# A change to a kernel

A Trainium2 kernel in raw Bass. Each change is traced through the code before it is run; then its result is given, and at the end why.

## The inputs

From the reference program:

~~~python
D_MODEL = 1024
BATCH = 1
SEQ = 1024
DEPTH = 2
N_A_LAYERS = DEPTH // 2
N_B_LAYERS = DEPTH - N_A_LAYERS
CONV_WIDTH = 31
N_HEADS = 8
HEAD_DIM = D_MODEL // N_HEADS // 2
V_DIM = 2 * HEAD_DIM
QK_WIDTH = N_HEADS * 2 * HEAD_DIM
V_WIDTH = N_HEADS * V_DIM
D_FF = -(-(8 * D_MODEL) // (3 * 256)) * 256
Q_BLOCK = 128
EPS = 1e-6
kernel_name = "yoco_conformer_diffattn_alibi"
_drawn_inputs = setup_inputs
def setup_inputs(seed: int = 0) -> dict:
    key = jax.random.key(seed)
    ks = iter(jax.random.split(key, 32))
    f32 = jnp.float32
    def nrm(shape, scale):
        return jax.random.normal(next(ks), shape, f32) * scale
    def gain(shape):
        return 1.0 + nrm(shape, 0.02)
    D = D_MODEL
    return {
        "x": nrm((BATCH, SEQ, D), 1.0),
        "conv_norm_g": gain((N_A_LAYERS, D)),
        "pw1_w": nrm((N_A_LAYERS, D, 2 * D), D ** -0.5),
        "pw1_b": nrm((N_A_LAYERS, 2 * D), 0.02),
        "dw_w": nrm((N_A_LAYERS, CONV_WIDTH, D), CONV_WIDTH ** -0.5),
        "dw_b": nrm((N_A_LAYERS, D), 0.02),
        "conv_ln_g": gain((N_A_LAYERS, D)),
        "conv_ln_b": nrm((N_A_LAYERS, D), 0.02),
        "pw2_w": nrm((N_A_LAYERS, D, D), D ** -0.5),
        "pw2_b": nrm((N_A_LAYERS, D), 0.02),
        "kv_norm_g": gain((D,)),
        "w_k": nrm((D, QK_WIDTH), D ** -0.5),
        "w_v": nrm((D, V_WIDTH), D ** -0.5),
        "attn_norm_g": gain((N_B_LAYERS, D)),
        "w_q": nrm((N_B_LAYERS, D, QK_WIDTH), D ** -0.5),
        "lambda_q1": nrm((N_B_LAYERS, HEAD_DIM), 0.1),
        "lambda_k1": nrm((N_B_LAYERS, HEAD_DIM), 0.1),
        "lambda_q2": nrm((N_B_LAYERS, HEAD_DIM), 0.1),
        "lambda_k2": nrm((N_B_LAYERS, HEAD_DIM), 0.1),
        "subln_g": gain((N_B_LAYERS, V_DIM)),
        "w_o": nrm((N_B_LAYERS, V_WIDTH, D), V_WIDTH ** -0.5),
        "ffn_norm_g": gain((DEPTH, D)),
        "ffn_w1": nrm((DEPTH, D, D_FF), D ** -0.5),
        "ffn_w3": nrm((DEPTH, D, D_FF), D ** -0.5),
        "ffn_w2": nrm((DEPTH, D_FF, D), D_FF ** -0.5),
        "final_norm_g": gain((D,)),
    }
def setup_inputs(seed=0):
    import zlib
    import numpy as np
    out = dict(_drawn_inputs(seed))
    spreads = {}
    factors = {'conv_norm_g': 3.462,
     'pw1_b': 2.898,
     'conv_ln_g': 2.968,
     'conv_ln_b': 3.198,
     'kv_norm_g': 4.477,
     'attn_norm_g': 6.401,
     'lambda_k2': 4.003,
     'subln_g': 6.205,
     'ffn_norm_g': 2.88,
     'final_norm_g': 2.812}
    for name, (base, spread) in spreads.items():
        noise = np.random.default_rng([zlib.crc32(name.encode()), seed]).standard_normal(out[name].shape)
        drawn = base * np.exp(spread * noise) if base else spread * noise
        out[name] = __import__('jax').numpy.asarray(drawn.astype(out[name].dtype))
    for name, factor in factors.items():
        out[name] = (out[name] * factor).astype(out[name].dtype)
    return out
~~~

## The kernel

This version passes the check below. Parts that the changes do not touch are left out, as marked.

~~~python
import math
from contextlib import ExitStack
from dataclasses import dataclass
import concourse.bass as bass
from concourse import mybir
F32 = mybir.dt.float32
F32R = mybir.dt.float32r
F16 = mybir.dt.float16
ALU = mybir.AluOpType
ACT = mybir.ActivationFunctionType
AX_X = mybir.AxisListType.X
P = 128
# ... lines 13 to 15 left out
KC = D // P
TB = T // P
F = 2816
FC = F // P
# ... lines 20 to 22 left out
HD = 64
EPS = 1e-6
LAMBDA_INIT = 0.8 - 0.6 * math.exp(-0.3)
QK_SCALE = HD ** -0.5
Q_SHIFT = 2.0 ** -9
MASKED = -65504.0
RING = 4
LA, LB = 0, 1
@dataclass(frozen=True)
class Ffn:
    layer: int
    halves: tuple
    sizes: tuple
    block0: int
    result0: int
    hidden0: int
    plain0: int
    added0: int
    scaled: bool
    tail: bool = False
    @property
    def nh(self):
        return len(self.halves)
    def first(self, g):
        return sum(self.sizes[:g])
    def order(self):
        b = self.block0
        for g, size in enumerate(self.sizes):
            for c in range(size):
                for what in ("w1", "w3"):
                    yield g, what, c, b
                    b += 1
            if self.tail and g == len(self.sizes) - 1:
                return
            for n in range(KC):
                yield g, "w2", n, b
                b += 1
    def blocks(self):
        return sum(2 * s + KC for s in self.sizes) - self.tail * KC
    def results(self):
        return self.blocks() * self.nh
    def result(self, b, i):
        return (b - self.block0) * self.nh + i
    def hidden(self, g, c, i):
        return self.hidden0 + (self.first(g) + c) * self.nh + i
    def plain(self, g, c, i):
        return self.plain0 + (self.first(g) + c) * self.nh + i
    def added(self, g, n, i):
        return self.added0 + (g * KC + n) * self.nh + i
    def last_added(self, n, i):
        return self.added(len(self.sizes) - 1, n, i)
PW1 = 0
PW2A = PW1 + 2 * KC
F0A = Ffn(0, (LA,), (8, 7, 7), PW2A + KC, 5 * KC, 0, 0, 0, True)
PW2B = F0A.block0 + F0A.blocks()
# ... lines 78 to 84 stand in the diff
UNITS = FC - CHUNKS0
PRODUCTS = 7
ALL_PRODUCTS = PRODUCTS * UNITS
USLOTS = 8
HC = KC // 2
A11, S2, A12, S1, S3, S4, A22 = range(PRODUCTS)
E_Q6, E_11, E_U4, E_22, E_U3, E_12, E_21 = range(1, 8)
# ... lines 92 to 98 stand in the diff
EARLY = 2
def ubank(q):
    return UBANKS[q % len(UBANKS)]
def uslot(q):
    return (q + 2 * (TAIL % RING)) % USLOTS
def down_slot(d):
    return uslot(ALL_PRODUCTS - USLOTS + 2 * (d % RING)) // 2
def turn_bank(t):
    return (0, 4, 0, 4, 2, 6, 2, 6)[t]
LATE = KC - 2
CONV_PE = KC - 1
DIAGS = 22
def pair(n, hf):
    return 2 * n + hf if n < LATE else 2 * LATE + 2 * hf + n - LATE
def results_through(b):
    if b < PW2A:
        return 2 * pair(b // 2, LB) + b % 2 + 1
    if b < F0A.block0:
        return 4 * KC + b - PW2A + 1
    if b < PW2B:
        return F0A.result0 + b - F0A.block0 + 1
    if b < F0B.block0:
        return F0A.result0 + F0A.results() + b - PW2B + 1
    if b < ATT0:
        return F0B.result0 + b - F0B.block0 + 1
    return F1.result0 + 2 * (b - F1.block0 + 1)
SUM_LN_A, SUM_F0A, SUM_LN_B, SUM_F0B, SUM_ATT_A, SUM_ATT_B, SUM_F1 = range(7)
ADDED_UP = (SUM_LN_A, SUM_F0A, SUM_LN_B, SUM_F0B, SUM_ATT_A, SUM_ATT_B, SUM_F1)
SUM_MATMULS = (1, 1, 1, 1, 1, 1, 2)
def square(v, k, hf=0):
    return v * KC + k if v < SUM_F1 else v * KC + 2 * k + hf
def sums_through(v, j):
    return sum(SUM_MATMULS[:v]) + j + 1
def squares_added(v, k, hf=0):
    return ADDED_UP.index(v) * (KC - 1) + (k if v < SUM_F1 else 2 * k - 1 + hf)
Y_TURN_AT = {(1, 2): 0, (1, 6): 1, (1, 10): 2, (1, 14): 3, (2, 4): 4, (2, 9): 5}
def y_behind(d):
    return Y_TURN_AT.get((d // FC, d % FC)) if d >= 0 else None
OP_PW1, OP_LN_A, OP_F0A, OP_LN_B, OP_F0B, OP_ATT, OP_F1 = 0, 2, 3, 4, 5, 6, 8
TAPS0 = 16
VEC_BEHIND = 3
CONV_OPS = CW + 1
STEPS = 5
MEAN_LAG = 2
CENTRE_AT, SUM_AT, ROOT_AT, SCALE_AT, SPLIT_AT = 55, 56, 61, 62, 64
ATT_SPLIT_AT, ATT_ROOT_AT = 4, 14
UP_END = F0A.blocks() - KC
FILL = [(1, 1, 1, 1), (2, 1, 1, 0), (2, 2, 1, 0), (2, 2, 1, 0), (2, 1, 2, 1), (2, 2, 2, 1), (3, 2, 2, 1), (4, 2, 2, 1)]
LAST_FILL = [(2, 2, 2, 1), (2, 2, 2, 1), (2, 2, 2, 1), (2, 2, 2, 1), (3, 2, 2, 1), (3, 2, 2, 1), (3, 2, 2, 1),
             (5, 2, 2, 2)]
LAST = HEADS - 1
ORDER = [(0, 2, 1, 3, 4, 5)] + [(0, 1, 2, 3, 4, 5)] * (HEADS - 2) + [(0, 2, 4, 1, 3, 5)]
RESULTS = [(n, LA) for n in range(4)] + [(n, LB) for n in range(4)] + [(n, hf) for n in range(4, KC) for hf in (LA, LB)]
STORED = HEADS - 2
OPERAND_AT = {(LAST - 1, 6): ((0, LA), (1, LA), (2, LA)),
# ... lines 154 to 207 left out
    bank, before, idle, holder = {}, {}, [0, 1, 6], {0: None, 1: None, 6: None}
# ... lines 209 to 236 left out
def trunk(nc, a, out):
    with ExitStack() as ctx:
# ... lines 239 to 280 left out
        g_dram = nc.dram_tensor("g_dram", (FC, 2, P, HT), F32, kind="Internal").ap()
# ... lines 282 to 326 left out
        ps = nc.alloc_psum_tensor("ps", [P, 8, HT], F32)
# ... lines 328 to 384 left out
        t1_ok = sem("t1_ok")
        t3_ok = sem("t3_ok")
# ... lines 387 to 427 left out
        up_mm = sem("up_mm")
        p1_ok = sem("p1_ok")
        u_ev = sem("u_ev")
# ... lines 431 to 463 left out
        def down_size(b):
            for f in (F0A, F0B, F1):
# ... lines 466 to 469 left out
            return HEADS - 1 if WO0 <= b < WO0 + KC else KC
# ... lines 471 to 474 left out
        def step_done(engine, d):
            if d % FC == FC - 1:
                engine.wait_ge(d_res, KC * (d // FC + 1))
            else:
                engine.wait_ge(d_step, d + 1 - d // FC)
        def tiles(u):
            c = CHUNKS0 + 2 * (u // 2)
            return ((c, LA), (c + 1, LB), (c, LB), (c + 1, LA))
        @block.sync
        def _(sp):
# ... lines 485 to 510 left out
            def ffn(f):
                u1 = w1[f.layer].rearrange("(k p) n -> p k n", p=P)
                u3 = w3[f.layer].rearrange("(k p) n -> p k n", p=P)
                u2 = w2[f.layer].rearrange("(k p) n -> p k n", p=P)
                for g, what, c, b in f.order():
                    c0 = f.first(g)
                    if what == "w2":
                        load(b, u2[:, c0:c0 + f.sizes[g], c * P:(c + 1) * P])
                    else:
                        load(b, cols(u1 if what == "w1" else u3, c0 + c))
            up1 = w1[F1.layer].rearrange("(k p) n -> p k n", p=P)
            up3 = w3[F1.layer].rearrange("(k p) n -> p k n", p=P)
            down = w2[F1.layer].rearrange("(k p) (n c) -> k p n c", p=P, c=P)
            def up_load(u):
                if u:
                    sp.wait_ge(u_lo, PRODUCTS * u)
                else:
                    sp.wait_ge(w_lo, TAIL)
                for r in range(2):
                    sp.dma_start(raw[r][:, :, :], cols(up3 if u % 2 else up1, CHUNKS0 + 2 * (u // 2) + r)) \
                        .then_inc(u_in[r], 16)
            def hidden_store(c):
                for hf in F1.halves:
                    sp.wait_ge(g_ok, F1.hidden(0, c, hf) + 1)
                    sp.dma_start(g_dram[c, hf], tmp1[:, hf, 1, :]).then_inc(g_st[hf], 16)
            def unit_store(u, j):
                sp.wait_ge(u_g, 4 * (u // 2) + j + 1)
                c, hf = tiles(u)[j]
                sp.dma_start(g_dram[c, hf], st[:, j, :]).then_inc(g_out[j], 16)
            def down_load(d):
                if d >= 4:
                    sp.wait_ge(dw_lo, d - 3)
                elif d >= 2:
                    sp.wait_ge(up_mm, ALL_PRODUCTS)
                else:
                    sp.wait_ge(u_lo, ALL_PRODUCTS)
                sp.dma_start(draw[d % 4][:, :, :], down[d % FC]).then_inc(dw_in[d % 4], 16)
            def hidden_load(d):
                if d >= 4:
                    sp.wait_ge(dg_lo, d - 3)
                else:
                    sp.wait_ge(up_mm, ALL_PRODUCTS - PRODUCTS + S2 + 1)
                k, (t0, w) = d % FC, PARTS[d // FC]
                hf, c0 = t0 // HT, t0 % HT
                if k < CHUNKS0:
                    sp.wait_ge(g_st[hf], 16 * (k + 1))
                else:
                    u = 2 * ((k - CHUNKS0) // 2)
                    sp.wait_ge(g_out[tiles(u).index((k, hf))], 16 * (u // 2 + 1))
                sp.dma_start(graw[d % 4][:, 0:w], g_dram[k, hf, :, c0:c0 + w]).then_inc(dg_in[d % 4], 16)
            def second_layer():
                blocks = list(F1.order())
                for _, what, c, b in blocks[0:4]:
                    load(b, cols(up1 if what == "w1" else up3, c))
                for i in range(len(blocks)):
# ... lines 566 to 572 stand in the diff
                for u in range(UNITS):
                    if u + 1 < UNITS:
                        up_load(u + 1)
                    else:
                        down_load(0)
                        down_load(1)
                    if u % 2:
                        for j in range(4):
                            if u == UNITS - 1 and j == 3:
                                down_load(2)
                                down_load(3)
                            unit_store(u, j)
                            if u == UNITS - 1 and j < 2:
                                hidden_load(2 * j)
                                hidden_load(2 * j + 1)
                for d in range(4, STEPS_D):
                    down_load(d)
                    hidden_load(d)
                    if d == 8:
                        for j in range(4):
                            sp.wait_ge(g_out[j], 16 * (UNITS // 2))
                        sp.dma_start(grow[:, :], a["final_norm_g"].unsqueeze(0).broadcast_to([P, D])) \
                            .then_inc(grow_in, 16)
                    t = y_behind(d - 8)
                    if t is not None:
                        y_store(t)
            def y_store(t):
                sp.wait_ge(y_ok, t + 1)
                sp.dma_start(out[0, t * P:(t + 1) * P, :], yout[:, t, :]).then_inc(stored, 16)
            for n in range(KC):
                load(PW2A + n, cols(pw2, n))
            ffn(F0A)
            for n in range(KC):
                load(PW2B + n, cols(pw2, n))
            ffn(F0B)
            wq = a["w_q"][0].rearrange("(k p) n -> p k n", p=P)
            wk = a["w_k"].rearrange("(k p) n -> p k n", p=P)
            wv = a["w_v"].rearrange("(k p) n -> p k n", p=P)
            def att_load(h, r):
                if h < HEADS:
                    load(att_block(h, r), (wq, wk, wv)[r][:, :, h * P:(h + 1) * P])
            def store(h):
                sp.wait_ge(o_ev, h + 1)
                sp.dma_start(o_dram[h], flat(orow[:, :, :])).then_inc(o_out, 16)
            def read_back(hf):
                sp.wait_ge(pj_mm, projected_through(LAST, 4 + hf))
                sp.wait_ge(o_out, 16 * STORED)
                for k in range(STORED):
                    sp.dma_start(oback[:, hf, k, :], o_dram[k, :, hf * HT:(hf + 1) * HT]).then_inc(o_in[hf][k], 16)
            wo = a["w_o"][0]
            wo_heads = wo[0:LAST * P, :].rearrange("(k p) n -> p k n", p=P)
            for r in (Q_R, K_R, V_R):
                att_load(0, r)
            att_load(1, Q_R)
            att_load(1, K_R)
            for h in range(HEADS):
                att_load(h + 1, V_R)
                if h == LAST - 1:
                    for n in range(2):
                        load(WO0 + n, cols(wo_heads, n))
# ... lines 633 to 636 left out
                if h == LAST:
                    load(WO0 + 2, cols(wo_heads, 2))
                if h >= LAST - 1:
                    read_back(h - LAST + 1)
            for n in range(3, KC):
                load(WO0 + n, cols(wo_heads, n))
            load(WO0 + KC, wo[LAST * P:HEADS * P, :].rearrange("p (k n) -> p k n", n=P))
# ... lines 644 to 692 left out
        def _(act):
            def squares(v, n, src, ready, value, hf=0):
# ... lines 695 to 697 left out
                if v in ADDED_UP:
# ... lines 699 to 701 left out
                    elif n >= 3:
                        act.wait_ge(acc_ok, squares_added(v, n - 2) if v < SUM_F1 else squares_added(v, n - 1, hf))
                    elif n == 2 and v == SUM_F1:
# ... lines 705 to 713 left out
            def hi(b):
# ... lines 715 to 718 left out
                if ATT0 <= b < WO0:
# ... lines 720 to 722 left out
                if b >= F1.block0 + RING or RING <= b < F1.block0:
                    act.wait_ge(mm, results_through(b - RING))
                elif b >= F1.block0:
# ... lines 726 to 792 left out
            def ln_split(hf, n):
# ... lines 794 to 797 left out
                if hf == LB and n == 0:
                    act.wait_ge(mm, F0A.result0 + UP_END)
# ... lines 800 to 819 left out
            def ffn(f, beside):
                for i, (g, what, c, b) in enumerate(f.order()):
                    if f is not F1:
                        hi(b + 2)
                    elif i:
                        hi(b + 2)
                    beside(i)
                    for j, hf in enumerate(f.halves):
                        h = f.hidden(g, c, j)
                        act_in = tmp1[:, hf, 0, :] if f.nh == 2 else tmp[:, c % 2, :]
                        if what == "w1" and f.scaled:
                            r = f.result(b, j)
                            act.wait_ge(mm, f.result0 + r + 1)
# ... lines 833 to 835 left out
                        elif what == "w1":
                            act.wait_ge(t1_ok, f.plain(g, c, j) + 1)
                            act.activation(act_in, act_in, ACT.Silu).then_inc(silu_ok, 1)
                        elif what == "w3" and f is not F1:
# ... lines 840 to 871 left out
            ffn(F0B, beside_f0b)
            for n in range(KC):
                att_high(LB, n, F0B)
                if n < 2:
                    att_square(LB, n, F0B)
            for n in range(2, KC):
                att_square(LB, n, F0B)
# ... lines 879 to 887 left out
            def wo_split(n):
                if n > KC:
                    return
                b = WO0 + n
# ... lines 892 to 894 left out
                elif n == 2:
# ... lines 896 to 931 left out
            def out_rows(h, hf):
# ... lines 933 to 935 left out
                elif h:
# ... lines 937 to 951 left out
            def row(h, i):
# ... lines 953 to 965 left out
                elif not last:
# ... lines 967 to 991 left out
                elif i == TB - 1:
# ... lines 993 to 1000 left out
            exps(0, 1)
            att_split(1, K_R)
            for h in range(HEADS):
                for i in range(TB):
                    row(h, i)
            out_copy(LAST, 1)
            out_rows(LAST, 1)
            out_squares(LAST, 1)
            out_root(LAST, 4, TB)
            operand_done = False
            for j in range(len(results_through_row(TB - 1)), 2 * KC):
                if j == OPERAND_END and not operand_done:
                    operand_high(LAST, LB)
                    operand_done = True
                if RESULTS[j][1]:
                    wo_split(RESULTS[j][0] + 4)
            if not operand_done:
                operand_high(LAST, LB)
            hi(F1.block0)
            hi(F1.block0 + 1)
            for n in range(KC):
                for hf in F1.halves:
                    act.wait_ge(wo_ev, 2 * KC + 2 * n + hf + 1)
                    act.activation(by_block(Sh[:, hf, n, :]), X(n, hf), ACT.Copy,
                                   scale=col("ffn_norm_g", KC + n)).then_inc(s_hi, 1)
            hi(F1.block0 + 2)
            for n in range(KC):
                for hf in F1.halves:
                    squares(SUM_F1, n, X(n, hf), wo_ev, 4 * KC, hf)
            for hf in F1.halves:
                root(6 + hf, hf, SUM_F1, hf, 6 + hf)
            def sum_parts():
                for k in range(HC):
                    for to, hf in ((tv[1], LA), (tv[2], LB)):
                        act.activation(by_block(to[:, k, :]), X(k, hf), ACT.Copy,
                                       scale=col("ffn_norm_g", KC + k)).then_inc(t_e, 1)
            def sum_high(n, value):
                for k in range(HC):
                    act.wait_ge(t_v, value + k + 1)
                    act.activation(Th[n][:, k, :], tv[n][:, k, :], ACT.Copy).then_inc(t_hi, 1)
            def up_high(u, j):
                q = PRODUCTS * u + j
                if j == A11:
                    for r in range(2):
                        act.wait_ge(u_in[r], 16 * (u + 1))
                if j in (S1, S2, S3, S4):
                    act.wait_ge(u_sum, 4 * u + (S1, S2, S3, S4).index(j) + 1)
                if q >= USLOTS:
                    act.wait_ge(up_mm, q - USLOTS + 1)
                else:
                    act.wait_ge(mm, results_through(TAIL - RING + q // 2))
                src = {A11: raw[0][:, 0:HC, :], A12: raw[0][:, HC:KC, :], A22: raw[1][:, HC:KC, :],
                       S2: s2v[:, :, :]}.get(j, Us[uslot(q)][:, :, :])
                act.activation(flat(Uh[uslot(q)]), flat(src), ACT.Copy).then_inc(u_hi, 1)
            def up_silu(u, j):
# ... lines 1056 to 1069 stand in the diff
            act.wait_ge(mm, results_through(TAIL - 1))
            sum_high(0, 0)
            up_high(0, A22)
            for u in range(UNITS):
                act.wait_ge(up_mm, PRODUCTS * u + 1)
                if u:
                    act.wait_ge(u_ev, READS * (u - 1) + E_11)
                else:
                    act.wait_ge(g_st[LA], 16 * CHUNKS0)
                act.activation(p1, ps[:, ubank(PRODUCTS * u + A11), :], ACT.Copy).then_inc(p1_ok, 1)
                for turn, js in enumerate(((A11,), (S2, A12, S1), (S3, S4), (A22,), ())):
                    if u + 1 < UNITS:
                        for j in js:
                            up_high(u + 1, j)
                    if u % 2 == 0 and turn < 4:
                        up_silu(u, turn)
            def y_square(t):
                act.wait_ge(yt_mm, t + 1)
                b0 = turn_bank(t)
                act.activation(flat(sq1[:, :, :]), flat(ps[:, b0:b0 + 2, :]), ACT.Square,
                               accum_out=yss[:, t:t + 1]).then_inc(yss_ok, 1)
                act.wait_ge(yss_ok, t + 1)
                act.activation(xrs[:, t:t + 1], yss[:, t:t + 1], ACT.Sqrt, bias=eps, scale=1.0 / D).then_inc(ysd_ok, 1)
            for d in range(STEPS_D):
                act.wait_ge(dw_in[d % 4], 16 * (d // 4 + 1))
                if d < RING:
                    act.wait_ge(up_mm, ALL_PRODUCTS - USLOTS + 2 * d + 2)
                else:
                    step_done(act, d - RING)
                act.activation(flat(Wh[down_slot(d)]), flat(draw[d % 4]), ACT.Copy).then_inc(dw_hi, 1)
                w = PARTS[d // FC][1]
                act.wait_ge(dg_in[d % 4], 16 * (d // 4 + 1))
                if d < 4:
                    act.wait_ge(up_mm, ALL_PRODUCTS - PRODUCTS + S3 + 1)
                act.activation(Dh[d % 4][:, 0:w], graw[d % 4][:, 0:w], ACT.Copy).then_inc(dg_hi, 1)
                t = y_behind(d - 3)
                if t is not None:
                    y_square(t)
            for t in range(TB - 2, TB):
                y_square(t)
        @block.vector
        def _(dve):
            def lo(b):
                if b >= BLOCKS:
                    return
                n = down_size(b)
                dve.wait_ge(w_hi, b + 1)
                dve.tensor_tensor(flat(ring_lo(b)), flat(raw[b % 2][:, 0:n, :]), flat(ring_hi(b)).bitcast(F32),
                                  ALU.subtract).then_inc(w_lo, 1)
            def add_square(v, n, hf=0):
                to, buf, j = (added_up(v)[:, :], sq, n - 1) if v < SUM_F1 else (acc1[:, hf, :], sq1, hf)
                dve.wait_ge(sq_ok, square(v, n, hf) + 1)
                if n > 1:
                    dve.wait_ge(acc_ok, squares_added(v, n - 1, hf))
                dve.tensor_tensor(to, to, buf[:, j % 2, :], ALU.add).then_inc(acc_ok, 1)
# ... lines 1125 to 1158 left out
            def conv(hf, i):
# ... lines 1160 to 1174 left out
                elif i == 1:
# ... lines 1176 to 1239 left out
            def pw2_out(hf, n):
                r = (F0A.result0 if hf == LA else F0B.result0) - KC + n
# ... lines 1242 to 1263 left out
            def ffn(f, beside):
# ... lines 1265 to 1270 left out
                for i, (g, what, c, b) in enumerate(f.order()):
# ... lines 1272 to 1275 left out
                    if f is not F1:
                        lo(b + 2)
                    elif i:
                        lo(b + 2)
                    beside(i)
                    for j, hf in enumerate(f.halves):
# ... lines 1282 to 1284 left out
                        plain, gated = (tmp1[:, hf, 0, :], tmp1[:, hf, 1, :]) if f.nh == 2 else \
                            (tmp[:, c % 2, :], tmp[:, 2 + c % 2, :])
                        if what == "w1" and not f.scaled:
                            dve.wait_ge(mm, f.result0 + r + 1)
                            if f is F1 and c:
                                dve.wait_ge(g_ok, h - 1)
                            dve.tensor_tensor(plain, ps[:, bank, :], rstd[:, hf, :], ALU.mult).then_inc(t1_ok, 1)
                        elif what == "w3" and f.scaled:
                            dve.wait_ge(mm, f.result0 + r + 1)
                            dve.wait_ge(silu_ok, h + 1)
                            dve.tensor_tensor(gated, ps[:, bank, :], plain, ALU.mult).then_inc(g_ok, 1)
                            left = g, c
                        elif what == "w3":
                            t = f.plain(g, c, j)
                            dve.wait_ge(mm, f.result0 + r + 1)
                            if f is F1 and c:
                                dve.wait_ge(g_st[hf], 16 * c)
                            dve.tensor_tensor(gated, ps[:, bank, :], rstd[:, hf, :], ALU.mult).then_inc(t3_ok, 1)
                            dve.wait_ge(t3_ok, t + 1)
                            dve.wait_ge(silu_ok, h + 1)
                            dve.tensor_tensor(gated, gated, plain, ALU.mult).then_inc(g_ok, 1)
                            if f is not F1:
                                left = g, c
                        elif what == "w2":
                            dve.wait_ge(mm, f.result0 + r + 1)
# ... lines 1310 to 1354 left out
            ffn(F0B, beside_f0b)
# ... lines 1356 to 1364 left out
            def wo_lo(n):
                if n > KC:
                    return
                b, size = WO0 + n, down_size(WO0 + n)
# ... lines 1369 to 1508 left out
            for j in range(len(results_through_row(TB - 1)), 2 * KC):
# ... lines 1510 to 1515 left out
                if j >= 2 * KC - 3 and j % 2:
                    lo(F1.block0 + (j - 2 * KC + 3) // 2)
            if not operand_done:
                operand_low_part(LAST, LB)
            for n in range(KC + 1):
                for hf in F1.halves:
                    if n < KC:
                        add_out(2 * KC + 2 * n + hf)
                for hf in F1.halves:
                    if n:
                        operand_low(OP_F1 * KC + 2 * n - 2 + hf, hf, n - 1, col("ffn_norm_g", KC + n - 1))
            lo(F1.block0 + 2)
            for n in range(1, KC):
                for hf in F1.halves:
                    add_square(SUM_F1, n, hf)
            for hf in F1.halves:
                recip(6 + hf, hf)
            dve.wait_ge(rstd_ok, 8)
            def sums_first():
                for k in range(HC):
                    dve.wait_ge(t_e, 2 * k + 2)
                    dve.tensor_tensor(tv[0][:, k, :], tv[2][:, k, :], tv[1][:, k, :], ALU.subtract).then_inc(t_v, 1)
                for k in range(HC):
                    dve.wait_ge(t_v, k + 1)
                    dve.scalar_tensor_tensor(by_block(tv[1][:, k, :]), X(HC + k, LB), col("ffn_norm_g", KC + HC + k),
                                             by_block(tv[0][:, k, :]), ALU.mult, ALU.subtract).then_inc(t_v, 1)
            def sums_last():
                for k in range(HC):
                    dve.wait_ge(t_v, HC + k + 1)
                    dve.scalar_tensor_tensor(by_block(tv[3][:, k, :]), X(HC + k, LA), col("ffn_norm_g", KC + HC + k),
                                             by_block(tv[1][:, k, :]), ALU.mult, ALU.subtract).then_inc(t_v, 1)
                for k in range(HC):
                    dve.scalar_tensor_tensor(by_block(tv[2][:, k, :]), X(HC + k, LB), col("ffn_norm_g", KC + HC + k),
                                             by_block(tv[2][:, k, :]), ALU.mult, ALU.subtract).then_inc(t_v, 1)
            def sum_low(n, turn):
                for k in range(HC):
                    dve.wait_ge(t_hi, HC * turn + k + 1)
                    dve.tensor_tensor(Tl[n][:, k, :], tv[n][:, k, :], Th[n][:, k, :].bitcast(F32),
                                      ALU.subtract).then_inc(t_lo, 1)
            def up_low(u, j):
                q = PRODUCTS * u + j
                r = uslot(q)
                src = {A11: raw[0][:, 0:HC, :], A12: raw[0][:, HC:KC, :], A22: raw[1][:, HC:KC, :],
                       S2: s2v[:, :, :]}.get(j, Us[r][:, :, :])
                dve.wait_ge(u_hi, q + 1)
                dve.tensor_tensor(flat(Ul[r]), flat(src), flat(Uh[r]).bitcast(F32), ALU.subtract).then_inc(u_lo, 1)
            def up_slot(u, j):
                q = PRODUCTS * u + j
                if q >= USLOTS:
                    dve.wait_ge(up_mm, q - USLOTS + 1)
                else:
                    dve.wait_ge(mm, results_through(TAIL - RING + q // 2))
                return Us[uslot(q)][:, :, :]
            def weight_sums_first(u):
                for r in range(2):
                    dve.wait_ge(u_in[r], 16 * (u + 1))
                s1 = up_slot(u, S1)
                dve.tensor_tensor(s1, raw[1][:, 0:HC, :], raw[1][:, HC:KC, :], ALU.add).then_inc(u_sum, 1)
                dve.wait_ge(u_sum, 4 * u + 1)
                dve.tensor_tensor(s2v[:, :, :], s1, raw[0][:, 0:HC, :], ALU.subtract).then_inc(u_sum, 1)
            def weight_sums_last(u):
                s3 = up_slot(u, S3)
                dve.tensor_tensor(s3, raw[0][:, 0:HC, :], raw[1][:, 0:HC, :], ALU.subtract).then_inc(u_sum, 1)
                dve.wait_ge(u_sum, 4 * u + 2)
# ... lines 1580 to 1595 stand in the diff
                        up_low(0, j)
            def read(u, j, reads, to, other):
                dve.wait_ge(up_mm, PRODUCTS * u + j + 1)
                dve.tensor_tensor(to, ps[:, ubank(PRODUCTS * u + j), :], other, ALU.add).then_inc(u_ev, 1)
                dve.wait_ge(u_ev, READS * u + reads)
            def result_of(u, i, j, reads, other, hf):
                c0 = u // 2
                to = va if u % 2 else st[:, i, :]
                if u % 2 == 0 and c0:
                    dve.wait_ge(g_out[i], 16 * c0)
                elif u % 2 and 4 * c0 + i:
                    dve.wait_ge(u_g, 4 * c0 + i)
                read(u, j, reads, to, other)
                dve.tensor_tensor(to, to, rstd[:, hf, :], ALU.mult).then_inc(u_t, 1)
                if u % 2:
                    dve.wait_ge(u_t, 4 * u + i + 1)
                    dve.wait_ge(u_silu, 4 * c0 + i + 1)
                    dve.tensor_tensor(st[:, i, :], to, st[:, i, :], ALU.mult).then_inc(u_g, 1)
            def down_low(d):
                dve.wait_ge(dw_hi, d + 1)
                dve.tensor_tensor(flat(Wl[down_slot(d)]), flat(draw[d % 4]), flat(Wh[down_slot(d)]).bitcast(F32),
                                  ALU.subtract).then_inc(dw_lo, 1)
                w = PARTS[d // FC][1]
                dve.wait_ge(dg_hi, d + 1)
                dve.tensor_tensor(Dl[d % 4][:, 0:w], graw[d % 4][:, 0:w], Dh[d % 4][:, 0:w].bitcast(F32),
                                  ALU.subtract).then_inc(dg_lo, 1)
            ffn(F1, beside_f1)
            sum_low(0, 3)
            up_low(0, A22)
            dve.wait_ge(t_lo, 4 * HC)
            for hf in F1.halves:
                dve.wait_ge(g_st[hf], 16 * CHUNKS0)
            for u in range(UNITS):
                more = u + 1 < UNITS
                dve.wait_ge(p1_ok, u + 1)
                read(u, S2, E_Q6, q6, p1)
                result_of(u, 0, A12, E_11, p1, LA)
                if more:
                    weight_sums_first(u + 1)
                    up_low(u + 1, A11)
                read(u, S1, E_U4, u4, q6)
                if more:
                    up_low(u + 1, S2)
                    up_low(u + 1, A12)
                    up_low(u + 1, S1)
                result_of(u, 1, S3, E_22, u4, LB)
                read(u, S3, E_U3, q6, q6)
                if more:
                    weight_sums_last(u + 1)
                result_of(u, 2, S4, E_12, u4, LB)
                if more:
                    up_low(u + 1, S3)
                    up_low(u + 1, S4)
                else:
                    for d in range(EARLY):
# ... lines 1651 to 1654 left out
            def down_adds(part):
                t0, w = PARTS[part]
                for i, n in enumerate(DOWN_ORDER[part]):
# ... lines 1658 to 1668 left out
            for d in range(STEPS_D):
                if d >= EARLY:
                    down_low(d)
                if d % FC == 2 and d > FC:
                    down_adds(d // FC - 1)
# ... lines 1674 to 1682 left out
        def _(pe):
# ... lines 1684 to 1794 left out
            def freed(f, r, first):
# ... lines 1796 to 1799 left out
                for g, what, c, b in f.order():
                    j = r - (b - f.block0) * f.nh
                    if 0 <= j < f.nh:
                        if what == "w1":
                            return (silu_ok, f.hidden(g, c, j) + 1) if f.scaled else (t1_ok, f.plain(g, c, j) + 1)
                        if what == "w3":
                            return (g_ok, f.hidden(g, c, j) + 1) if f.scaled else (t3_ok, f.plain(g, c, j) + 1)
# ... lines 1807 to 1858 left out
            ffn(F0B, OP_F0B, lambda r: (x_ok, 2 * KC - 4 + r + 1), beside_f0b)
            def bank_free(key):
# ... lines 1861 to 1863 left out
                elif b[0] == "p":
                    pe.wait_ge(pj_ev, projected_through(b[1], b[2]))
                elif b[0] == "y":
                    pe.wait_ge(orow_ok, 2 * b[1] + b[2] + 1)
                elif b[0] == "b":
                    pe.wait_ge(o_lo, OPERAND_TURN[b[1:]] + 1)
                elif b[0] == "r":
# ... lines 1871 to 1948 left out
            def out_free(j):
                if ("r", j) in BANK:
                    bank_free(("r", j))
                elif j < 2 * KC and ("r", j - 4) in BANK:
# ... lines 1953 to 1955 left out
            def out_product(u):
                j, k = u // LAST, u % LAST
                n, hf = RESULTS[j]
                if k == 0:
                    pe.wait_ge(w_lo, WO0 + n + 1)
# ... lines 1961 to 1966 left out
            def out_last(j):
                n, hf = (j - 2 * KC) // 2, j % 2
                k = LAST
                pe.wait_ge(w_lo, WO0 + KC + 1)
# ... lines 1971 to 1996 left out
                weights_turn(h, i, 0)
                fill(h, i, 1)
                if i < 2:
                    v_turn(h, i)
                fill(h, i, 2)
                if i >= 4:
                    weights_turn(h, i, 1)
                fill(h, i, 3)
                for k, hf in OPERAND_AT.get((h, i), ()):
                    operand_turn(k, hf)
                if i == TB - 1 and h < LAST:
                    scores(t + 1)
            for turn, m in enumerate(ORDER[0]):
                if turn == 2:
                    sum_up(SUM_ATT_B)
                project(0, m, 0, KC, turn if turn < 4 else None)
                if turn == 4:
                    scores(0)
            for h in range(HEADS):
                for i in range(TB):
                    row(h, i)
            for u in range(OUT_DONE, OUT_UNITS):
                if u == OUT_DONE + 3:
                    values(LAST, 3)
                if u == OUT_DONE + 6:
                    out_turn(LAST, 1)
                if u == OPERAND_END * LAST:
                    operand_turn(LAST, LB)
                out_product(u)
            if OPERAND_END == 2 * KC:
                operand_turn(LAST, LB)
            for j in range(2 * KC, 4 * KC):
                out_last(j)
            def beside_f1(i):
                if i == 1:
                    for hf in F1.halves:
                        sum_up(SUM_F1, hf, 6 + hf)
            ffn(F1, OP_F1, lambda r: (wo_ev, 2 * KC if r < 2 else 4 * KC), beside_f1)
            quarters = {A11: (Sh[:, LA, 0:HC], Sl[:, LA, 0:HC]), A12: (Sh[:, LA, HC:KC], Sl[:, LA, HC:KC]),
                        S4: (Sh[:, LB, HC:KC], Sl[:, LB, HC:KC]), S1: (Th[0], Tl[0]), S2: (Th[1], Tl[1]),
                        S3: (Th[2], Tl[2]), A22: (Th[3], Tl[3])}
            last_read = {S2: E_Q6, A12: E_11, S1: E_U4, S3: E_U3, S4: E_12, A22: E_21}
            sums_of = {S2: 1, S3: 3, A22: 2, S1: 4}
            def product_read(q):
                u, j = q // PRODUCTS, q % PRODUCTS
                if j == A11:
                    pe.wait_ge(p1_ok, u + 1)
                else:
                    pe.wait_ge(u_ev, READS * u + last_read[j])
            def up_product(u, j):
                q = PRODUCTS * u + j
                pe.wait_ge(u_lo, q + 1)
                if u == 0 and j in sums_of:
                    pe.wait_ge(t_lo, HC * sums_of[j])
                if q >= len(UBANKS):
                    product_read(q - len(UBANKS))
# ... lines 2053 to 2063 stand in the diff
                    ins = product(ps[:, ubank(q), :], Uh[r][:, k, :], Ul[r][:, k, :], h[:, k, :], l[:, k, :], k == 0,
                                  k == HC - 1)
                ins.then_inc(up_mm, 1)
            for u in range(UNITS):
                for j in range(PRODUCTS):
                    up_product(u, j)
            def down_free(part, n):
                bank = DOWN_BANK[part][n][0]
                if part == 0:
                    product_read(ALL_PRODUCTS - KC + DOWN_ORDER[0].index(n))
                elif part == 1:
                    pe.wait_ge(dx_ok, DOWN_ORDER[0].index(bank) + 1)
                else:
                    pe.wait_ge(y_ok, 4)
            def y_chunks(t, chunks):
                part = 0 if t < 4 else t // 2 - 1
                if chunks[0] == 0 and t % 4 >= 2:
                    pe.wait_ge(y_ok, t - 1)
                for k in chunks:
                    pe.wait_ge(dx_ok, KC * part + (k + 1 if t >= TB - 2 else KC))
                    ins = transpose(ps[:, turn_bank(t) + k // 4, (k % 4) * P:(k % 4 + 1) * P], xT[:, t, k, :])
                    if k == KC - 1:
                        ins.then_inc(yt_mm, 1)
            for d in range(STEPS_D):
                part, k = d // FC, d % FC
                w = PARTS[part][1]
                pe.wait_ge(dw_lo, d + 1)
                pe.wait_ge(dg_lo, d + 1)
                r = down_slot(d)
                for n in DOWN_ORDER[part]:
                    bank, c0 = DOWN_BANK[part][n]
                    if k == 0:
                        down_free(part, n)
                    ins = product(ps[:, bank, c0:c0 + w], Wh[r][:, n, :], Wl[r][:, n, :], Dh[d % 4][:, 0:w],
                                  Dl[d % 4][:, 0:w], k == 0 and c0 == 0, k == FC - 1 and c0 + w == HT)
                    if k == FC - 1:
                        ins.then_inc(d_res, 1)
                if k < FC - 1:
                    ins.then_inc(d_step, 1)
                t = y_behind(d)
                if t is not None:
                    y_chunks(t, range(KC))
            for k in range(KC):
                for t in range(TB - 2, TB):
                    y_chunks(t, (k,))
_INS = ["x", "conv_norm_g", "pw1_w", "pw1_b", "dw_w", "dw_b", "conv_ln_g", "conv_ln_b", "pw2_w", "pw2_b", "kv_norm_g",
        "w_k", "w_v", "attn_norm_g", "w_q", "lambda_q1", "lambda_k1", "lambda_q2", "lambda_k2", "subln_g", "w_o",
        "ffn_norm_g", "ffn_w1", "ffn_w3", "ffn_w2", "final_norm_g"]
def kernel(**inputs):
    import numpy as _np
    import concourse.bacc as _bacc
    from concourse import mybir as _mybir
    from concourse.bass_utils import run_bass_kernel_spmd as _run
    nc = _bacc.Bacc("TRN2", target_bir_lowering=False, num_devices=1)
    arrays, args = {}, {}
# ... lines 2119 to 2125 left out
    return r.results[0]["out_0_dram"]
~~~

## The check

Each version is built for the chip and then run in the instruction-level simulator with its race detector on. The run must end, and the outputs must be finite and agree with the reference within bounds. A version can fail by a data race, a semaphore race, a deadlock, NaN or inf, wrong values, a read of memory that it has not written, or a refusal by the build. The simulator fills memory that was never written with NaN and refuses most reads of bytes that still belong to an earlier tile.

## Change 1, to the kernel above

~~~diff
--- before.py
+++ after.py
@@ -78,7 +78,7 @@
 F0B = Ffn(0, (LB,), (8, 7, 7), PW2B + KC, F0A.result0 + F0A.results() + KC, FC, 0, 3 * KC, False)
 ATT0 = F0B.block0 + F0B.blocks()
 WO0 = ATT0 + 3 * HEADS
-F1 = Ffn(1, (LA, LB), (4,), WO0 + KC + 1, F0B.result0 + F0B.results(), 2 * FC, FC, 6 * KC, False, True)
+F1 = Ffn(1, (LA, LB), (2,), WO0 + KC + 1, F0B.result0 + F0B.results(), 2 * FC, FC, 6 * KC, False, True)
 TAIL = F1.block0 + F1.blocks()
 BLOCKS = TAIL
 CHUNKS0 = F1.sizes[0]
@@ -92,7 +92,7 @@
 READS = 7
 UBANKS = (6, 7, 4, 5, 0, 1, 2, 3)
 PARTS = ((0, HT), (HT, HT // 2), (HT + HT // 2, HT // 2))
-DOWN_ORDER = ((2, 3, 6, 7, 4, 5, 0, 1), tuple(range(KC)), tuple(range(KC)))
+DOWN_ORDER = ((0, 1, 2, 3, 6, 7, 4, 5), tuple(range(KC)), tuple(range(KC)))
 DOWN_BANK = (tuple((n, 0) for n in range(KC)), tuple(((2, 3, 6, 7)[n // 2], n % 2 * HT // 2) for n in range(KC)),
              tuple(((4, 5, 0, 1)[n // 2], n % 2 * HT // 2) for n in range(KC)))
 STEPS_D = len(PARTS) * FC
@@ -566,7 +566,7 @@
                     if i + 4 < len(blocks):
                         _, what, c, b = blocks[i + 4]
                         load(b, cols(up1 if what == "w1" else up3, c))
-                    if i == 6:
+                    if i == 2:
                         up_load(0)
                     if i % 2:
                         hidden_store(i // 2)
@@ -1056,14 +1056,13 @@
                 act.wait_ge(u_t, 4 * u + j + 1)
                 act.activation(st[:, j, :], st[:, j, :], ACT.Silu).then_inc(u_silu, 1)
             def beside_f1(i):
+                if i == 1:
+                    sum_parts()
                 if i == 2:
-                    sum_parts()
-                if i == 4:
                     sum_high(1, HC)
-                if i == 5:
+                if i == 3:
                     sum_high(3, 2 * HC)
                     sum_high(2, 3 * HC)
-                if i == 7:
                     for j in range(A22):
                         up_high(0, j)
             ffn(F1, beside_f1)
@@ -1580,16 +1579,14 @@
                 s4 = up_slot(u, S4)
                 dve.tensor_tensor(s4, raw[0][:, HC:KC, :], s2v[:, :, :], ALU.subtract).then_inc(u_sum, 1)
             def beside_f1(i):
+                if i == 1:
+                    sums_first()
+                if i == 2:
+                    sums_last()
+                    sum_low(1, 0)
                 if i == 3:
-                    sums_first()
-                if i == 4:
-                    sums_last()
-                if i == 5:
-                    sum_low(1, 0)
-                if i == 6:
                     sum_low(3, 1)
                     sum_low(2, 2)
-                if i == 7:
                     weight_sums_first(0)
                     weight_sums_last(0)
                     for j in range(A22):
@@ -2053,11 +2050,11 @@
                 elif q < 2:
                     pe.wait_ge(std_ok, 8)
                 elif q < 4:
+                    pe.wait_ge(t1_ok, F1.plain(0, CHUNKS0 - 1, 1) + 1)
+                elif q < 6:
+                    pe.wait_ge(t3_ok, F1.plain(0, CHUNKS0 - 1, 1) + 1)
+                else:
                     pe.wait_ge(t3_ok, F1.plain(0, CHUNKS0 - 2, 1) + 1)
-                elif q < 6:
-                    pe.wait_ge(t1_ok, F1.plain(0, CHUNKS0 - 1, 1) + 1)
-                else:
-                    pe.wait_ge(t3_ok, F1.plain(0, CHUNKS0 - 1, 1) + 1)
                 h, l = quarters[j]
                 r = uslot(q)
                 for k in range(HC):
~~~

### Trace

1. The diff, in order.
- `F1` sizes go from (4,) to (2,). `CHUNKS0` 4→2, F1 blocks 8→4, F1 results 16→8, `UNITS` 18→20, `ALL_PRODUCTS` 126→140.
- `DOWN_ORDER[0]` becomes (0,1,2,3,6,7,4,5): bank order of the first down part.
- SP: `up_load(0)` moves from i 6 to i 2 (raw[0], raw[1], `u_in`).
- ACT `beside_f1`: `sum_parts` at 1, `sum_high(1)` at 2, `sum_high(3)`, `sum_high(2)` and six `up_high` at 3 (tv, Th, Uh).
- DVE `beside_f1`: `sums_first` at 1, `sums_last` and `sum_low(1,0)` at 2, the rest at 3 (tv, Tl, Us, s2v, Ul).
- PE `up_product`: waits for q 2..7 change (banks 4,5,0,1,2,3).

2. Slots. `TAIL` drops by 4, so `TAIL % RING` stays. `uslot(q)//2` is (q//2 + TAIL%4)%4, the ring slot of block TAIL-4+q//2. That is the block whose results `up_high` and `up_slot` await through `results_through(TAIL - RING + q // 2)`. TAIL-RING is now `F1.block0`: q 0,1 wait for result0+2, q 2,3 for +4, q 4,5 for +6, q 6,7 for +8. `down_slot(d)` starts from 132, even, so pairs stay aligned; ACT waits `up_mm` 134, 136, 138, 140, covering both products of each slot.

3. First PSUM banks of the products. Which F1 result last used each bank? The bank rule in F1 is on lines left out, but the old waits pin it: old results 10,11 guarded banks 4,5, results 12,13 banks 0,1, results 14,15 banks 2,3, and sums sit in 6,7. That fits r % 6. Now r 0,1 (w1 c0) use 0,1; r 2,3 (w3 c0) use 2,3; r 4,5 (w1 c1) use 4,5; r 6,7 (w3 c1) use 0,1. Products q 2,3 (banks 4,5) wait for `t1_ok` of chunk 1; q 4,5 (banks 0,1) for `t3_ok` of chunk 1; q 6,7 (banks 2,3) for `t3_ok` of chunk 0. Each is the DVE read of that bank's last result. q 0,1 keep `std_ok` 8. q 8 on uses `product_read(q - 8)`, starting with `p1_ok` 1.

4. Down banks. Part 0 waits `product_read(132 + index)`. Products 132..139 have q%8 = 4,5,6,7,0,1,2,3, so banks 0,1,2,3,6,7,4,5, exactly the new tuple. 132 is unit 18 A22 (`u_ev` 133), 133 is unit 19 A11 (`p1_ok` 20), 139 is A22 (`u_ev` 140). Part 1 on bank 2 waits `dx_ok` 3, and `down_adds` enumerates the same tuple, so bank 2 is the third add; bank 7 waits 6. Its body is partly left out. Part 2 uses 4,5,0,1 after `y_ok` 4, and the turns there already waited `dx_ok` for all of part 0.

5. SP order. Blocks 0..3 are loaded up front; i+4<4 never holds. i=1: `hidden_store(0)`. i=2: `up_load(0)` waits `w_lo` TAIL. i=3: `hidden_store(1)`. Could `up_load(0)` starve chunk 1's store? The last `lo` is `lo(block0+3)`, at DVE i=1, which needs ACT's `hi` at its i=1. Both precede anything waiting on `u_in`. That same `w_lo` proves ACT and DVE have finished with raw[0] and raw[1].

6. Deadlock walk through F1.
- PE i=0 gives results 0,1; `sum_up` at i=1 lets `root` and `recip` finish, so DVE passes `rstd_ok` 8. DVE i=0 gives `t1_ok`; ACT does Silu c0.
- ACT i=1: `hi(block0+3)`, then `sum_parts` (t_e 1..8). DVE i=1: `lo`, then `sums_first`, waiting t_e 2..8 and its own t_v 1..4, ending at t_v 8; then w3 c0.
- ACT i=2: `sum_high(1, 4)` waits t_v 5..8, already on the way. DVE i=2: `sums_last` takes t_v to 16; `sum_low(1,0)` waits t_hi 1..4; then t1 of c1, whose `g_ok` wait is for c0. ACT Silu c1 follows.
- ACT i=3: `sum_high(3, 8)` and `(2, 12)` need t_v 9..16, issued. `up_high` then waits `u_in` 16, mm up to +6 and u_sum 1..4. DVE i=3: `sum_low(3,1)`, `(2,2)` wait t_hi 8 and 12, then both weight sums precede its `up_low`s. PE i=2 results (+6) need only `w_lo` and `wo_ev`. PE i=3 needs `t1_ok` of c0 and `w_lo` TAIL. No circle appears.
- DVE w3 c1 waits `g_st` 16, from `hidden_store(0)`, issued before `up_load(0)`.

7. Is anything overwritten sooner by the advanced sums? `sum_parts` now follows Silu c0, whose `t1_ok` follows `rstd_ok` 8, hence all squares and sum matmuls. ACT's own `wo_ev` waits up to 4*KC put all output matmuls behind it. The step from i=1 to i=2 on ACT formerly added only a `hi`. The allocation of tv, Th and s2v is left out. `sum_high(0)`, the one guarded by all F1 results, keeps `results_through(TAIL - 1)`; the other Th writes formerly ran while F1 matmuls were still pending at i 4 and 5, so nothing printed suggests they touch F1 operands.

8. t_lo numbering: order of n is 1,3,2,0, and `sums_of` has S2:1, A22:2, S3:3, S1:4. It agrees.

9. Units. u=19 gives c=2+18=20, chunks 20 and 21, the last of 22. `g_out` reaches 160 = 16*(UNITS//2). `hidden_load(2)` and `(3)` are now for k=2,3 ≥ `CHUNKS0`, a new branch: k=2 waits `g_out[0]` 16, k=3 waits `g_out[3]` 16. Could another store meet that count? SP reaches them after `u_g` 38; DVE had already waited `g_out[i]` 144 in unit 18 before reusing st. Each semaphore's earlier stores had all landed, so the count cannot be met by a mixture. The Trainium skill's DMA page warns of two in-flight DMAs sharing a semaphore; the 144 waits exclude the first store from that case.

10. Last-unit circle: `down_low(0)` and `(1)` run before the last A22 read. Their loads need `u_lo` 140, issued in unit 18. ACT needs `up_mm` 134 and 136 for weights and 138 for Dh; products through 137 need only banks read in unit 18 or earlier. `hidden_load(0)` and `(1)` follow `unit_store(19, 0)`, already produced. This ends without a block.

11. Arithmetic. Two more chunks pass through the seven-product scheme with the same hi/lo split; rounding changes hardly at all. Weight columns `CHUNKS0 + 2*(u//2) + r` match `tiles`.

12. Weighing: no fault found. The riskiest new access is PE's reuse of banks 0,1 by products 4,5, closed by `pe.wait_ge(t3_ok, F1.plain(0, CHUNKS0 - 1, 1) + 1)`. Residual doubt lies in aliases of tv, Th and s2v on lines left out. The version is expected to pass.

Verdict before the run: it passes the check (chance of passing: 85 in 100).

### Result

The version passed the check. It also gave the right result on a Trainium2 chip.

## Why change 1 passed

A near version failed with a data race:

~~~text
PsumBankConflict: PSUM bank conflict (core 0): PE WRITE(ps) and the earlier DVE READ(ps) both use PSUM bank 5, partitions 0-31, and nothing orders them: the earlier instruction is DVE instruction #2349 and engine PE is only synchronized with DVE instructions through #2346.
Prior Instruction I-9277 : DVE TensorTensor wait:S[up_mm]>=140 out=[dt.float32@va_109_set:[[512, 128], [1, 512]]] in=[dt.float32@ps_set+2560:[[4096, 128], [1, 512]], dt.float32@q6_107_set:[[512, 128], [1, 512]]] op=AluOpType.add  update:S[u_ev]++1
[cut]
~~~

From that version to this one:

~~~diff
--- before.py
+++ after.py
@@ -93,5 +93,5 @@
 UBANKS = (6, 7, 4, 5, 0, 1, 2, 3)
 PARTS = ((0, HT), (HT, HT // 2), (HT + HT // 2, HT // 2))
-DOWN_ORDER = ((2, 3, 6, 7, 4, 5, 0, 1), tuple(range(KC)), tuple(range(KC)))
+DOWN_ORDER = ((0, 1, 2, 3, 6, 7, 4, 5), tuple(range(KC)), tuple(range(KC)))
 DOWN_BANK = (tuple((n, 0) for n in range(KC)), tuple(((2, 3, 6, 7)[n // 2], n % 2 * HT // 2) for n in range(KC)),
              tuple(((4, 5, 0, 1)[n // 2], n % 2 * HT // 2) for n in range(KC)))
~~~

The easiest place to break is the hand-over of PSUM banks from the last eight products to the first down part. `down_free` waits with `product_read(ALL_PRODUCTS - KC + DOWN_ORDER[0].index(n))`, so for each of these waits to cover its own bank's last read, the tuple must list banks in the order in which those products use them. This rule comes from the code.

With 20 units, `ALL_PRODUCTS` is 140. Products 132 to 139 use `UBANKS` entries 4, 5, 6, 7, 0, 1, 2, 3, which are banks 0, 1, 2, 3, 6, 7, 4, 5. That is the new tuple, and bank 5 waits for product 139, `u_ev` 140.

The near version kept (2, 3, 6, 7, 4, 5, 0, 1), right for 126 products. Bank 5 then stood at index 5 and waited for product 137, only `u_ev` 138. The message names the unordered DVE read: `up_mm` >= 140, ps+2560, which is 5 * 512, bank 5. The PE write is likely the k = 0 down product with n = 5. PE's knowledge through #2346 likely comes from the `dw_lo` and `dg_lo` waits at d = 0; the body of that DVE loop is left out.

The PSUM page says TensorE and VectorE must not be in one bank and quadrant at once.

The trace in hindsight. Step 4 decided it: it recounted products 132 to 139 onto banks 0, 1, 2, 3, 6, 7, 4, 5 and gave bank 5 the `u_ev` 140 wait, the very order that the near version lacked. Step 12 named products 4 and 5 on banks 0, 1 as the riskiest access; that wait is sound, but the near run failed at the down part.

Step 3 inferred the F1 bank rule from the old waits, step 4 met a partly hidden `down_adds`, step 7 left the placing of tv, Th and s2v open, and step 10 leaned on an unprinted loop body. The simulator's pass settles these for the checker, and the chip run gave the right result.

To carry over. When a change alters the number of products that rotate through PSUM banks, recompute which bank each of the last ones uses and compare that with every table whose index selects the wait for a bank's reader.
